# A change to a kernel

A Trainium2 kernel in raw Bass. Each change is traced through the code before it is run; then its result is given, and at the end why.

## The inputs

From the reference program:

~~~python
D_MODEL = 1024
BATCH = 1
SEQ = 512
DEPTH = 2
HEAD_DIM = 64
N_HEADS_A = 8
N_HEADS_B = 8
WIDTH_A = N_HEADS_A * HEAD_DIM
WIDTH_B = N_HEADS_B * HEAD_DIM
DILATED_CONFIGS = ((128, 1), (512, 4), (2048, 16))
SEG = 128
Q_BLOCK = 128
RET_HEADS = 4
RET_QK_DIM = D_MODEL // RET_HEADS
RET_V_DIM = 2 * D_MODEL // RET_HEADS
RET_CHUNK = 128
MLP_HIDDEN = 4 * D_MODEL
RMS_EPS = 1e-6
GN_EPS = 1e-6
EVEN_IN = 3 * WIDTH_A + 3 * WIDTH_B + N_HEADS_B
ODD_IN = 6 * D_MODEL
N_EVEN = (DEPTH + 1) // 2
N_ODD = DEPTH // 2
kernel_name = "hybrid_dilated_fox_retention_trunk"
_drawn_inputs = setup_inputs
def setup_inputs(seed: int = 0) -> dict:
    key = jax.random.key(seed)
    ks = jax.random.split(key, 12)
    f32 = jnp.float32
    out_scale = (2.0 * DEPTH) ** -0.5
    def dense(k, shape, fan_in, scale=1.0):
        return jax.random.normal(k, shape, f32) * (scale * fan_in ** -0.5)
    return {
        "x": jax.random.normal(ks[0], (BATCH, SEQ, D_MODEL), f32),
        "norm_mix_g": 1.0 + 0.02 * jax.random.normal(ks[1], (DEPTH, D_MODEL), f32),
        "norm_ffn_g": 1.0 + 0.02 * jax.random.normal(ks[2], (DEPTH, D_MODEL), f32),
        "even_w_in": dense(ks[3], (N_EVEN, D_MODEL, EVEN_IN), D_MODEL),
        "even_b_f": 2.0 + 0.5 * jax.random.normal(ks[4], (N_EVEN, N_HEADS_B), f32),
        "even_w_out": dense(ks[5], (N_EVEN, WIDTH_A + WIDTH_B, D_MODEL), WIDTH_A + WIDTH_B, out_scale),
        "odd_w_in": dense(ks[6], (N_ODD, D_MODEL, ODD_IN), D_MODEL),
        "odd_w_out": dense(ks[7], (N_ODD, 2 * D_MODEL, D_MODEL), 2 * D_MODEL, out_scale),
        "ffn_w_in": dense(ks[8], (DEPTH, D_MODEL, MLP_HIDDEN), D_MODEL),
        "ffn_w_out": dense(ks[9], (DEPTH, MLP_HIDDEN, D_MODEL), MLP_HIDDEN, out_scale),
        "final_g": 1.0 + 0.02 * jax.random.normal(ks[10], (D_MODEL,), f32),
    }
def setup_inputs(seed=0):
    import zlib
    import numpy as np
    out = dict(_drawn_inputs(seed))
    spreads = {}
    factors = {'norm_mix_g': 3.677, 'norm_ffn_g': 3.289, 'final_g': 2.927}
    for name, (base, spread) in spreads.items():
        noise = np.random.default_rng([zlib.crc32(name.encode()), seed]).standard_normal(out[name].shape)
        drawn = base * np.exp(spread * noise) if base else spread * noise
        out[name] = jnp.asarray(drawn.astype(out[name].dtype))
    for name, factor in factors.items():
        out[name] = (out[name] * factor).astype(out[name].dtype)
    return out
~~~

## The kernel

This version passes the check below. Parts that the changes do not touch are left out, as marked.

~~~python
from contextlib import ExitStack
import numpy as np
import concourse.bass as bass
from concourse import mybir
F32 = mybir.dt.float32
F32R = mybir.dt.float32r
BF16 = mybir.dt.bfloat16
ALU = mybir.AluOpType
ACT = mybir.ActivationFunctionType
P = 128
S = 512
D = 1024
TT = S // P
# ... lines 14 to 18 left out
RH = 4
HID = 4096
CHUNKS = HID // D
EPS = 1e-6
PASSES = ((0, 0), (0, 1), (1, 0))
# ... lines 24 to 29 left out
A11, A12, S1, S4, S2, S3, A22 = ("A11", "A12", "S1", "S4", "S2", "S3", "A22")
# ... lines 31 to 41 left out
W_SLOTS = 3
# ... lines 43 to 51 left out
USE = {key: n for n, key in enumerate(USES)}
# ... lines 53 to 99 left out
def use_slot(use):
    return (use + 2) % W_SLOTS
def a_slot(g, i):
    return (7 * g + i) % A_SLOTS
def use_done(use, t=1):
    return 2 * PRODUCT_COUNT[USES[use]] + t + 1
# ... lines 106 to 155 left out
def out_order(h, j):
    return (j % 2, j // 2) if h == RH - 1 else (j // 4, j % 4)
def trunk(nc, x_in, norm_mix_g, norm_ffn_g, even_w_in, even_b_f, even_w_out, odd_w_in, odd_w_out,
# ... lines 159 to 167 left out
    with ExitStack() as ctx:
# ... lines 169 to 172 left out
        w_slots = [sb(f"w{s}", [P, 2, 4, 512], F32R) for s in range(W_SLOTS)]
# ... lines 174 to 187 left out
        w_slots.append(nc.alloc_sbuf_tensor_at("w_raw", [P, 2, 4, 512], F32R, offset=raw_at + 4 * 4096))
        h_ops = nc.alloc_sbuf_tensor_at("h_ops", [P, 8, 2, 4, 256], F32R, offset=h_at)
        h_f = nc.alloc_sbuf_tensor_at("h_f", [P, 16384], F32, offset=h_at)
        ident = sb("ident", [P, P])
# ... lines 192 to 201 left out
        gn_stats = sb("gn_stats", [P, 4, 6])
        gn_mv = sb("gn_mv", [P, 4, 2])
        gn_var = sb("gn_var", [P, 4])
# ... lines 205 to 234 left out
        H_BLOCK = {A11: 0, A12: 1, A22: 3, S1: 4, S4: 5, S2: 6, S3: 7}
# ... lines 236 to 243 left out
        def a_source(stage, op):
            blocks = a_blocks(stage)
            return {A11: blocks["11"], A12: blocks["12"], A22: blocks["22"], S1: s_tmp, S2: s_tmp, S4: blocks["12"],
# ... lines 247 to 249 left out
        def panel_part(s, a, k):
            return w_slots[PAIRS[s][k // 4]][:, a, k % 4, :]
        def panel_quarter(s, a, c):
            return w_slots[PAIRS[s][c // 2]][:, a, 2 * (c % 2):2 * (c % 2) + 2, :]
        def w_flat(slot, a, half):
            return w_slots[slot][:, a].rearrange("p k n -> p (k n)")[:, 1024 * half:1024 * half + 1024]
# ... lines 256 to 260 left out
        def used(use):
            kind, n, part = USES[use]
            if kind == "qk":
                return (qa_done, n + 1) if part == 0 else (qk_done, 4 * n + 4)
            if kind == "out":
                return out_done, 8 * n + (4 * part + 4 if n < RH - 1 else 7 + part)
            return p_done, use_done(use)
# ... lines 268 to 271 left out
            return hf[:, 4 * b:4 * b + 4, P * tile:P * tile + P]
        def pair_of(first, b):
            return bank[first + b][:, :].rearrange("p (k n) -> p k n", k=2)
        rq_parts = arena_q[:, 4096:8192].rearrange("p (a w k n) -> p a w k n", a=2, w=2, k=2)
        att_parts = arena_q[:, 8192:10752].rearrange("p (a n) -> p a n", a=2)
        att_tmp = gain[:, :].rearrange("p (s n) -> p s n", s=2)
        y_sb = arena[:, 0:2048].rearrange("p (t n) -> p t n", t=TT)
        decay = arena[:, 2048:4096].rearrange("p (h n) -> p h n", h=RH)
        rv_parts = [arena_q[:, o:o + 2048].rearrange("p (t n) -> p t n", t=TT) for o in (4096, 6144)]
        rv_f = arena[:, 6144:8192].rearrange("p (t n) -> p t n", t=TT)
# ... lines 282 to 287 stand in the diff
        lo_split = sem("lo_split")
        job_done = sem("job_done")
        aev = sem("aev")
        lev = sem("lev")
        dev = sem("dev")
        x_landed = [sem(f"x_landed{t}") for t in range(TT)]
        ident_landed = sem("ident_landed")
        const_landed = sem("const_landed")
        wf_landed = sem("wf_landed")
        gain_landed = sem("gain_landed")
# ... lines 298 to 360 left out
        v_lo = sem("v_lo")
        g_ready = sem("g_ready")
        rs_done = sem("rs_done")
        att_prod = sem("att_prod")
        att_hi = sem("att_hi")
        att_ready = sem("att_ready")
        ro_done = sem("ro_done")
        gn_st = sem("gn_st")
        gn_ag = sem("gn_ag")
        gn_v = sem("gn_v")
        gn_r = sem("gn_r")
        y_part = sem("y_part")
        y_ready = sem("y_ready")
        yT_done = sem("yT_done")
        yT_hi = sem("yT_hi")
        yT_lo = sem("yT_lo")
# ... lines 377 to 379 left out
        def _(sp):
            def load_x(t):
                sp.dma_start(x[:, t, :], x_tiles[t]).then_inc(x_landed[t], 16)
            def quarter(n, c, srcs):
# ... lines 384 to 387 left out
                for e, src in enumerate(srcs):
# ... lines 389 to 408 left out
            sp.dma_start(ident[:, :], c_ident).then_inc(ident_landed, 16)
# ... lines 410 to 433 left out
            def tile_free(key, half):
                kind, n, part = key
                if kind == "mlp":
# ... lines 437 to 443 left out
                    elif n == 2 * CHUNKS:
                        split_done({B11: ("out", RH - 1, 0), B21: ("vg", RH - 1, T3), "B12": ("out", RH - 1, 1),
                                    B22: ("vg", RH - 1, T4)}[part], half)
# ... lines 447 to 460 left out
                elif kind == "out" and n < RH - 1:
# ... lines 462 to 512 left out
        def _(pe):
# ... lines 514 to 526 left out
            def first_stage(g, i):
                layer, use = g // CHUNKS, first_use(g, i)
# ... lines 529 to 531 left out
                if g % CHUNKS == 0:
                    if op in (S1, S4, S2, S3):
                        pe.wait_ge(hs_lo, 4 * (norm - 1) + (S1, S4, S2, S3).index(op) + 1)
                    else:
                        pe.wait_ge(hT_lo, ht_count(norm, *{A11: (1, 0), A12: (1, 1), A22: (3, 1)}[op]))
                for b in range(2):
# ... lines 538 to 561 left out
                    for m in range(2):
                        for k in range(4):
                            if b == 0 and m == 0 and k % 2 == 0:
                                pe.wait_ge(m_lo, 2 * use + k // 2 + 1)
# ... lines 566 to 572 left out
            def second_stage(g, i, t):
                first, starts, (dg, before), _, _, _ = PRODUCTS[i]
                use = second_use(g, i)
# ... lines 576 to 585 left out
                for k in range(4):
                    if t == 0 and k % 2 == 0:
                        pe.wait_ge(m_lo, 2 * use + k // 2 + 1)
# ... lines 589 to 698 left out
            def value_part(q, c):
                pe.wait_ge(lo_split, c + 1)
                pe.wait_ge(hT_lo, 2 * q + 1 + c // 2)
                for k in (2 * c, 2 * c + 1):
                    for i, (a, b) in enumerate(PASSES):
# ... lines 704 to 719 left out
            def project(j, k, stat, mov):
                if k == 0:
                    e_job_free(j)
                for i, (a, b) in enumerate(PASSES):
# ... lines 724 to 765 left out
            def beside(steps, jobs_k):
                pieces = 10 * len(steps)
                for i, (j, k) in enumerate(jobs_k):
# ... lines 769 to 790 left out
            def w_ready(use, k):
                if k % 2 == 0:
                    pe.wait_ge(m_lo, 2 * use + k // 2 + 1)
            def qk_part(h, q, part, tokens, waits):
                use = USE["qk", h, part]
                first = ((0, 1, 2, 3) if h else (2, 3, 0, 1))[q]
                for k in range(4):
                    if waits:
                        w_ready(use, k)
                    for i, (a, b) in enumerate(PASSES):
                        stat = w_slots[use_slot(use)][:, a, k, P * q:P * q + P]
                        if tokens is None:
                            mov, dst = h_ops[:, part:part + 3:2, b, k, :], bank[first][:, :].rearrange("p (t n) -> p t n", t=2)
                        else:
                            mov, dst = h_ops[:, part + 2 * tokens, b, k, :], bank[first][:, 256 * tokens:256 * tokens + 256]
# ... lines 806 to 828 left out
            def r_qk(h):
                for part in range(2):
                    for q in range(4):
                        if part == 0 and q < 2:
                            pe.wait_ge(vg_copied[2], 2 * (h - 1) + q + 1)
                        elif part == 0:
                            pe.wait_ge(v_lo, 4 * (h - 1) + q + 1)
# ... lines 836 to 840 left out
            def r_scores(h):
                for s in range(4):
# ... lines 843 to 847 left out
                    for k in range(2):
                        for i, (a, b) in enumerate(PASSES):
# ... lines 850 to 852 left out
                    mm.then_inc(rs_done, 1)
            def value_gate(h, i):
                op, value = FIRST[i]
                use = USE["vg", h, value]
                first = (2, 4, 0, 0, 2, 2, 2)[i]
                if h == 0 and op in (S1, S4, S2, S3):
                    pe.wait_ge(hs_lo, 4 + (S1, S4, S2, S3).index(op) + 1)
                for b in range(2):
# ... lines 861 to 868 left out
                    elif i == 4:
                        pe.wait_ge(vg_copied[0], 2 * h + b + 1)
                    elif i > 4:
                        pe.wait_ge(vg_summed, 6 * h + 2 * (i - 4) + b + 1)
                    for k in range(4):
                        if b == 0:
                            w_ready(use, k)
                        for n, (p, q) in enumerate(PASSES):
                            mm = pe.matmul(bank[first + b][:, :], h_ops[:, H_BLOCK[op], p, k, P * b:P * b + P],
                                           w_slots[use_slot(use)][:, q, k, :],
# ... lines 879 to 894 stand in the diff
                        if k == 0:
# ... lines 896 to 904 stand in the diff
                    elif h < RH - 1:
                        pe.wait_ge(att_prod, 4 * (h + 1) + 4)
# ... lines 907 to 918 stand in the diff
                        turn_xn(3, (j - 4) // 2)
            first_qk()
# ... lines 921 to 927 stand in the diff
                r_scores(h)
                value_gate(h, 0)
# ... lines 930 to 937 stand in the diff
        @block.scalar
        def _(act):
            def split(n, c, slot, first_job=None):
                if first_job is not None:
                    act.wait_ge(job_done, first_job)
                act.wait_ge(raw_landed[c], 32 * n + 32)
                nc.scalar.activation(panel_quarter(slot, 0, c), raw[:, c], ACT.Copy).then_inc(hi_split, 1)
            def square_sum(norm, t):
                if norm == 0:
                    act.wait_ge(x_landed[t], 16)
# ... lines 948 to 970 left out
            def hT_parts(norm, t):
                for b in range(2):
                    act.wait_ge(xnT_done, 8 * norm + 2 * t + b + 1)
                    c = P * token_tile(norm, t)
                    nc.scalar.activation(hT[0][:, 4 * b:4 * b + 4, c:c + P],
                                         bank[4 + 2 * (t % 2) + b][:, :].rearrange("p (k n) -> p k n", k=4),
                                         ACT.Copy).then_inc(hT_hi, 1)
            def h_parts(norm, t):
                for b in range(2):
                    act.wait_ge(xnT_done, 8 * norm + 2 * t + b + 1)
                    src = bank[4 + 2 * (t % 2) + b][:, :].rearrange("p (k n) -> p k n", k=4)
                    if norm == 2 or t < 2 or b == 1:
                        tile = token_tile(norm, t)
                        c = P * (tile % 2)
                        nc.scalar.activation(h_ops[:, 2 * (tile // 2) + b, 0, :, c:c + P], src, ACT.Copy).then_inc(hT_hi, 1)
                    nc.scalar.activation(f32_block(norm, t, b), src, ACT.Copy).then_inc(h_copied, 1)
            def h_sum_hi(norm, op):
                act.wait_ge(s_made, sums_of(norm) + (S1, S2, S4, S3).index(op) + 1)
                nc.scalar.activation(h_ops[:, H_BLOCK[op], 0], a_source("odd" if norm == 2 else 0, op),
                                     ACT.Copy).then_inc(hs_hi, 1)
            def use_hi(key, half):
                use, tile = USE[key], use_tile(key)
                if use < W_SLOTS:
                    act.wait_ge(job_done, JOB_O - 4 * (use == 0))
                else:
                    act.wait_ge(*used(use - W_SLOTS))
# ... lines 997 to 1000 left out
                nc.scalar.activation(w_flat(use_slot(use), 0, half), raws[tile][:, 1024 * half:1024 * half + 1024],
                                     ACT.Copy).then_inc(m_hi, 1)
# ... lines 1003 to 1005 left out
            def w_hi(stage, i, half):
                use_hi(("mlp", stage, VALUES[stage % 2][i]), half)
            def w_hi_both(stage, i):
                w_hi(stage, i, 0)
                w_hi(stage, i, 1)
            def part_copy(g, n, b):
# ... lines 1012 to 1019 left out
                nc.scalar.activation(hidden_part(j, b, tokens), pair_of(first, b), ACT.Copy).then_inc(part_copied[n], 1)
# ... lines 1021 to 1036 left out
            def operand_hi(g, i):
# ... lines 1038 to 1044 left out
                else:
                    act.wait_ge(s_made, sums_of(2 * (g // CHUNKS) + 1) + 4 * (g % CHUNKS + 1) + (S1, S2, S4, S3).index(op) + 1)
                nc.scalar.activation(a_ring[a_slot(g, i)][:, 0], a_source(1, op), ACT.Copy).then_inc(a_hi, 1)
            def mlp(g):
                stage, last = 2 * g, g % CHUNKS == CHUNKS - 1
                if g % CHUNKS == 0:
                    h_sum_hi(2 * (g // CHUNKS) + 1, S1)
                    w_hi_both(stage, 3)
                    h_sum_hi(2 * (g // CHUNKS) + 1, S4)
# ... lines 1054 to 1056 left out
                    w_hi_both(stage, 4)
# ... lines 1058 to 1060 left out
                    w_hi_both(stage, 5)
                    part_copy(g, 2, 0)
                    part_copy(g, 2, 1)
                    w_hi_both(stage, 6)
                    relu(g, 0)
                    square(g, 0)
                else:
                    w_hi_both(stage, 2)
                    part_copy(g, 0, 0)
                    part_copy(g, 0, 1)
                    w_hi_both(stage, 3)
                    w_hi(stage, 4, 0)
                    relu(g, 0)
                    w_hi(stage, 4, 1)
# ... lines 1075 to 1077 left out
                    w_hi_both(stage, 5)
                    part_copy(g, 2, 0)
                    part_copy(g, 2, 1)
                    w_hi_both(stage, 6)
                w_hi_both(stage + 1, 0)
# ... lines 1083 to 1088 left out
                w_hi(stage + 1, 1, 0)
                relu_last(g, 0)
                w_hi(stage + 1, 1, 1)
# ... lines 1092 to 1094 left out
                w_hi_both(stage + 1, 2)
                for i in range(3, 7):
                    operand_hi(g, i)
                    w_hi_both(stage + 1, i)
                if not last:
                    w_hi_both(stage + 2, 0)
                    w_hi_both(stage + 2, 1)
# ... lines 1102 to 1119 left out
            def norm_tiles(norm):
# ... lines 1121 to 1127 left out
                w_hi_both(stage, 1)
                w_hi(stage, 2, 0)
                h_parts(norm, 2)
                w_hi(stage, 2, 1)
# ... lines 1132 to 1145 left out
            nc.scalar.activation(wf_stack[:, :, 0:32].rearrange("p k (a n) -> p k a n", a=4),
                                 wf.rearrange("p k (a n) -> p k a n", a=1).to_broadcast([P, KT, 4, NFOX]),
                                 ACT.Copy).then_inc(wf_hi, 1)
# ... lines 1149 to 1157 left out
            def output_hi(pair):
                act.wait_ge(oT_done, pair + 1)
                nc.scalar.activation(oT[0][:, pair, :], bank[7][:, :], ACT.Copy).then_inc(oT_hi, 1)
            def copy_turned(g, u):
                act.wait_ge(ptT_done, 3 * g + u + 1)
                o, n = OFF[UNITS[u][0]], (512, 384, 384)[u]
                nc.scalar.activation(probT[:, o:o + n], bank[4 + (3 * g + u) % 2][:, 0:n],
                                     ACT.Copy).then_inc(pt_s, 1)
# ... lines 1166 to 1173 left out
            for n, (kind, i) in enumerate(E_PANELS):
                for q in range(4):
# ... lines 1176 to 1178 left out
                    elif q < 2:
                        w_hi(0, 0, q)
                    if kind == "v":
# ... lines 1182 to 1186 left out
                        nc.scalar.activation(v_sb[:, q, :], bank[e_bank(j)][:, :], ACT.Copy).then_inc(aev, 1)
                    if kind == "qk":
# ... lines 1189 to 1193 left out
                        for head, own in enumerate(ROWS):
                            if which == 0:
                                last = nc.scalar.activation(q_stack[own, st, head, :], src[own, :], ACT.Copy,
                                                            scale=HD ** -0.5)
                            else:
                                for rows in ROWS:
                                    last = nc.scalar.activation(k_stack[rows, st, head, :], src[own, :], ACT.Copy)
# ... lines 1201 to 1203 left out
                if n == 0:
                    act.wait_ge(job_done, GATE_JOB + 1)
                    nc.scalar.activation(gate[:, 2, :], bank[GATE_JOB % 2][32:GATE_COLS, :], ACT.Copy
# ... lines 1207 to 1217 left out
            def r_qk_hi(h, q):
                act.wait_ge(qk_done, 4 * h + q + 1)
                src = bank[((0, 1, 2, 3) if h else (2, 3, 0, 1))[q]]
                nc.scalar.activation(rq_parts[:, 0, q // 2, q % 2, :], src[:, :], ACT.Copy).then_inc(qk_hi, 1)
            def r_att_hi(h, s):
                o, n = ATT_OFF[s], S - P * s
                act.wait_ge(att_prod, 4 * h + s + 1)
                nc.scalar.activation(att_parts[:, 0, o:o + n], att_tmp[:, s % 2, 0:n], ACT.Copy).then_inc(att_hi, 1)
            def r_scale(h, t):
                act.wait_ge(gn_r, 4 * h + t + 1)
                act.wait_ge(y_part, 4 * h + t + 1)
                nc.scalar.activation(y_sb[:, t, :], y_sb[:, t, :], ACT.Copy,
# ... lines 1230 to 1238 stand in the diff
                    act.wait_ge(out_done if h else rs_done, 8 * h if h else 4)
                dst, first = ((rv_f[:, b, :], 2), (y_sb[:, 2 + b, :], 0), (y_sb[:, b, :], 0))[n]
                nc.scalar.activation(dst, bank[first + b][:, :], ACT.Copy).then_inc(vg_copied[n], 1)
            def r_v_hi(h, t):
                if t < 2:
                    act.wait_ge(vg_summed, 6 * h + t + 1)
                    src = rv_f[:, t, :]
                else:
                    act.wait_ge(p_done, use_done(USE["vg", h, T4], t - 2))
                    src = bank[t][:, :]
                nc.scalar.activation(rv_parts[0][:, t, :], src, ACT.Copy).then_inc(v_hi, 1)
            def gate_silu(h, t):
                act.wait_ge(vg_summed, 6 * h + 2 + t + 1)
                nc.scalar.activation(y_sb[:, t, :], y_sb[:, t, :], ACT.Silu).then_inc(g_ready, 1)
            def after(h):
                return [("qk", h + 1, 0), ("qk", h + 1, 1)] if h < RH - 1 else [("out", h, 0), ("out", h, 1)]
            def r_head(h):
                vg = [("vg", h, v) for _, v in FIRST]
                if h == 0:
                    h_sum_hi(2, S1)
                    use_hi_both(vg[0])
                    for op in (S4, S2, S3):
# ... lines 1261 to 1267 left out
                else:
                    r_scale(h - 1, 0)
                    r_scale(h - 1, 1)
                    use_hi(vg[0], 0)
                    r_scale(h - 1, 2)
                    use_hi(vg[0], 1)
                    r_scale(h - 1, 3)
# ... lines 1275 to 1281 left out
                    r_turn(h - 1, 0)
                    r_att_hi(h, 3)
                    for k in range(1, 4):
                        r_turn(h - 1, k)
# ... lines 1286 to 1298 left out
                vg_copy(h, 2, 1)
                use_hi_both(vg[6])
                gate_silu(h, 0)
                gate_silu(h, 1)
                use_hi_both(after(h)[0])
                gate_silu(h, 2)
                gate_silu(h, 3)
                use_hi(after(h)[1], 0)
                r_v_hi(h, 2)
                use_hi(after(h)[1], 1)
# ... lines 1309 to 1319 stand in the diff
        @block.vector
        def _(dve):
            def split(n, c, slot):
                dve.wait_ge(hi_split, 4 * n + c + 1)
                nc.vector.tensor_tensor(panel_quarter(slot, 1, c), raw[:, c], panel_quarter(slot, 0, c).bitcast(F32),
                                        ALU.subtract).then_inc(lo_split, 1)
            def variance(norm, t):
                dve.wait_ge(ss_ready, 4 * norm + t + 1)
                if norm == 4 and t == TT - 1:
                    nc.vector.tensor_tensor(ssum[:, t:t + 1], ssum[:, t:t + 1], ssum[:, 0:1],
                                            ALU.add).then_inc(sum_joined, 1)
                    dve.wait_ge(sum_joined, 1)
                nc.vector.tensor_scalar(var[:, t:t + 1], ssum[:, t:t + 1], 1.0 / D, EPS, ALU.mult,
                                        ALU.add).then_inc(var_ready, 1)
            def normed(norm, t):
                if t == 0:
                    dve.wait_ge(gain_landed, 16 * (norm + 1))
                dve.wait_ge(rstd_ready, 4 * norm + t + 1)
                if norm < 4 and t >= 2:
                    dve.wait_ge(xnT_done, 8 * norm + 2 * (t - 2) + 2)
                if norm == 4 and t >= 2:
                    dve.wait_ge(out_saved[t % 2], 16)
                halves = 2 if norm == 4 and t == TT - 1 else 1
                for f in range(halves):
                    c = slice(f * D // halves, (f + 1) * D // halves)
                    nc.vector.scalar_tensor_tensor(out=xn_of(norm)[:, t % 2, c], in0=x[:, token_tile(norm, t), c], scalar=rstd[:, t:t + 1],
                                                   in1=gain[:, c], op0=ALU.mult, op1=ALU.mult).then_inc(xn_ready, 1)
            def hT_parts(norm, t):
                for b in range(2):
# ... lines 1349 to 1351 left out
                    nc.vector.tensor_tensor(hT[1][:, 4 * b:4 * b + 4, c:c + P],
                                            bank[4 + 2 * (t % 2) + b][:, :].rearrange("p (k n) -> p k n", k=4),
                                            hi, ALU.subtract).then_inc(hT_lo, 1)
            def h_parts(norm, t):
                for b in range(2):
                    if norm == 2 or t < 2 or b == 1:
# ... lines 1358 to 1361 left out
                        nc.vector.tensor_tensor(h_ops[:, block, 1, :, c:c + P], f32_block(norm, t, b),
                                                h_ops[:, block, 0, :, c:c + P].bitcast(F32),
                                                ALU.subtract).then_inc(hT_lo, 1)
            def residual(parity, f, t, jobs_done):
                dve.wait_ge(job_done, jobs_done)
                v = x[:, t, 512 * f:512 * f + 512]
                nc.vector.tensor_tensor(v, bank[parity][:, :], v, ALU.add).then_inc(dev, 1)
            def use_lo(key, half):
                use = USE[key]
                dve.wait_ge(m_hi, 2 * use + half + 1)
                nc.vector.tensor_tensor(w_flat(use_slot(use), 1, half),
                                        raws[use_tile(key)][:, 1024 * half:1024 * half + 1024],
                                        w_flat(use_slot(use), 0, half).bitcast(F32), ALU.subtract).then_inc(m_lo, 1)
# ... lines 1375 to 1377 left out
            def w_lo(stage, i, half):
                use_lo(("mlp", stage, VALUES[stage % 2][i]), half)
            def norm_of(t):
                variance(0, t)
                normed(0, t)
# ... lines 1383 to 1396 left out
            nc.vector.tensor_copy(ident_bf[:, :], ident[:, :]).then_inc(consts_made, 1)
            nc.vector.tensor_copy(causal_bf[:, :], causal).then_inc(consts_made, 1)
            dve.wait_ge(wf_hi, 1)
            nc.vector.tensor_tensor(wf_stack[:, :, 32:GATE_COLS], wf, wf_stack[:, :, 0:NFOX].bitcast(F32),
                                    ALU.subtract).then_inc(wf_lo, 1)
            def logits(h, u):
# ... lines 1403 to 1413 left out
                for tb in UNITS[u]:
# ... lines 1415 to 1417 left out
                    nc.vector.tensor_tensor_reduce(
                        out=prob[:, h % 2, OFF[tb]:OFF[tb] + n], in0=bank[2 + (3 * h + u) % 2][:, col:col + n],
                        in1=tab, scale=-1.0, scalar=BIG, op0=ALU.add, op1=ALU.min,
# ... lines 1421 to 1426 left out
            def normalise(pair):
# ... lines 1428 to 1436 left out
                nc.vector.tensor_tensor(o_sb.rearrange("p (k n) -> p k n", k=8),
                                        bank[6][:, :].rearrange("p (k n) -> p k n", k=8),
                                        rden[:, :].rearrange("p (k o) -> p k o", o=1).to_broadcast([P, 8, HD]),
                                        ALU.mult).then_inc(o_norm, 1)
            def output_lo(pair):
                dve.wait_ge(oT_hi, pair + 1)
                nc.vector.tensor_tensor(oT[1][:, pair, :], bank[7][:, :], oT[0][:, pair, :].bitcast(F32),
                                        ALU.subtract).then_inc(oT_lo, 1)
# ... lines 1445 to 1454 left out
            for n, (kind, i) in enumerate(E_PANELS):
                for q in range(4):
# ... lines 1457 to 1459 left out
                    if kind == "qk":
# ... lines 1461 to 1463 left out
                        for head, own in enumerate(ROWS):
                            if which == 0:
                                last = nc.vector.scalar_tensor_tensor(
                                    out=q_stack[ROWS[1 - head], st, head, :], in0=src[own, :], scalar=HD ** -0.5,
                                    in1=q_stack[own, st, head, :].bitcast(F32), op0=ALU.mult, op1=ALU.subtract)
                            else:
                                last = nc.vector.tensor_tensor(k_lo[own, st, head, :], src[own, :],
                                                               k_stack[own, st, head, :].bitcast(F32), ALU.subtract)
                        last.then_inc(lev, 1)
                    if kind == "out":
# ... lines 1474 to 1478 left out
                        elif q < 2:
                            w_lo(0, 0, q)
                    if kind == "out" and i == 1:
                        variance(1, q)
                        normed(1, q)
                        if q == TT - 1:
                            w_lo(0, 1, 0)
                            w_lo(0, 1, 1)
# ... lines 1487 to 1493 left out
                if n == 0:
                    dve.wait_ge(gate_low, 1)
                    nc.vector.scalar_tensor_tensor(out=gate[:, 0, :], in0=bank[GATE_JOB % 2][0:NFOX, :],
                                                   scalar=bias_f[:, 0:1], in1=gate[:, 2, :], op0=ALU.add,
                                                   op1=ALU.add).then_inc(dev, 1)
                    dve.wait_ge(dev, 1)
                    nc.vector.scalar_tensor_tensor(out=gate[:, 1, :], in0=gate[:, 0, :], scalar=-1.0, in1=gate[:, 0, :],
                                                   op0=ALU.mult, op1=ALU.max).then_inc(gate_abs, 1)
# ... lines 1502 to 1504 left out
                    nc.vector.tensor_tensor_scan(negc, gate[:, 1, :], gate[:, 3, :], 0.0, ALU.add,
                                                 ALU.subtract).then_inc(negc_ready, 1)
            h_parts(1, TT - 1)
            def operand_sum(stage, count, which):
                a = a_blocks(stage)
                if which == S1:
                    nc.vector.tensor_tensor(s_tmp, a["21"], a["22"], ALU.subtract).then_inc(s_made, 1)
                elif which == S2:
                    dve.wait_ge(s_made, count + 1)
                    nc.vector.tensor_tensor(s_tmp, s_tmp, a["11"], ALU.subtract).then_inc(s_made, 1)
                elif which == S4:
                    dve.wait_ge(s_made, count + 2)
                    nc.vector.tensor_tensor(a["12"], a["12"], s_tmp, ALU.add).then_inc(s_made, 1)
                else:
                    dve.wait_ge(s_made, count + 3)
                    nc.vector.tensor_tensor(a["21"], a["11"], a["21"], ALU.subtract).then_inc(s_made, 1)
# ... lines 1521 to 1527 left out
            def h_sum_lo(norm, op):
                dve.wait_ge(hs_hi, 4 * (norm - 1) + (S1, S4, S2, S3).index(op) + 1)
                nc.vector.tensor_tensor(h_ops[:, H_BLOCK[op], 1], a_source("odd" if norm == 2 else 0, op),
                                        h_ops[:, H_BLOCK[op], 0].bitcast(F32), ALU.subtract).then_inc(hs_lo, 1)
            def hidden_sum(g, n, b):
# ... lines 1533 to 1537 left out
                nc.vector.tensor_tensor(v, v, pair_of(other, b), ALU.add if n == 0 else ALU.subtract).then_inc(h_summed, 1)
            def hidden_operand_sum(g, which):
                if which == S1:
# ... lines 1541 to 1548 left out
                elif which == S4:
# ... lines 1550 to 1552 left out
            def operand_lo(g, i):
                dve.wait_ge(a_hi, 7 * g + i + 1)
                slot = a_ring[a_slot(g, i)]
                nc.vector.tensor_tensor(slot[:, 1], a_source(1, SECOND[i][0]), slot[:, 0].bitcast(F32),
                                        ALU.subtract).then_inc(a_lo, 1)
            def add_product(g, i, t):
# ... lines 1559 to 1564 left out
                if PRODUCTS[i][5]:
                    nc.vector.tensor_tensor(v, v, product, ALU.subtract).then_inc(p_added, 1)
                else:
                    nc.vector.tensor_tensor(v, product, v, ALU.add).then_inc(p_added, 1)
            def w_lo_both(stage, i):
                w_lo(stage, i, 0)
                w_lo(stage, i, 1)
            def mlp(g):
                stage, last, start = 2 * g, g % CHUNKS == CHUNKS - 1, 2 * (g // CHUNKS) + 1
                if g % CHUNKS == 0:
                    h_sum(start, S1)
                    w_lo_both(stage, 2)
                    h_sum_lo(start, S1)
                    h_sum(start, S2)
                    h_sum(start, S4)
                    w_lo(stage, 3, 0)
                    h_sum_lo(start, S4)
                    w_lo(stage, 3, 1)
# ... lines 1583 to 1597 left out
                if g % CHUNKS == 0:
                    hidden_sum(g, 1, 0)
                    w_lo(stage, 6, 0)
                    hidden_sum(g, 1, 1)
                    w_lo(stage, 6, 1)
# ... lines 1603 to 1609 left out
                hidden_operand_sum(g, S1)
# ... lines 1611 to 1615 left out
                hidden_operand_sum(g, S4)
# ... lines 1617 to 1636 left out
                if not last:
                    w_lo(stage + 2, 0, 0)
                    add_product(g, 5, 0)
                    w_lo(stage + 2, 0, 1)
# ... lines 1641 to 1646 left out
                variance(norm, 0)
                add_product(g, 5, 0)
                normed(norm, 0)
                variance(norm, 1)
                add_product(g, 5, 1)
                normed(norm, 1)
# ... lines 1653 to 1659 left out
                else:
                    variance(norm, 2)
                    normed(norm, 2)
                add_product(g, 6, 1)
                if norm == 2:
                    use_lo(("qk", 0, 1), 1)
                    variance(norm, 2)
                    normed(norm, 2)
                variance(norm, 3)
                normed(norm, 3)
# ... lines 1670 to 1674 left out
            def r_qk_lo(h, q):
# ... lines 1676 to 1678 left out
                nc.vector.tensor_tensor(lo, src[:, :], hi.bitcast(F32), ALU.subtract).then_inc(qk_lo, 1)
            def att_product(h, s):
# ... lines 1681 to 1684 left out
                if s >= 2:
                    dve.wait_ge(att_ready, 4 * h + s - 1)
                elif h:
                    dve.wait_ge(att_ready, 4 * h)
                dve.wait_ge(rs_done, 4 * h + s + 1)
                nc.vector.tensor_tensor(att_tmp[:, s % 2, 0:n], bank[s % 2][:, 0:n], decay[:, h, 0:n],
                                        ALU.mult).then_inc(att_prod, 1)
            def att_low(h, s):
                o, n = ATT_OFF[s], S - P * s
                dve.wait_ge(att_hi, 4 * h + s + 1)
                nc.vector.tensor_tensor(att_parts[:, 1, o:o + n], att_tmp[:, s % 2, 0:n],
                                        att_parts[:, 0, o:o + n].bitcast(F32), ALU.subtract).then_inc(att_ready, 1)
            def r_norm(h):
                def stats(t):
                    nc.vector.bn_stats(gn_stats[:, t, :], bank[4 + t][:, :]).then_inc(gn_st, 1)
                def aggregate(t):
                    nc.vector.bn_aggr(gn_mv[:, t, :], gn_stats[:, t, :]).then_inc(gn_ag, 1)
                dve.wait_ge(ro_done, 4 * h + 1)
                stats(0)
                dve.wait_ge(ro_done, 4 * h + 2)
                dve.wait_ge(gn_st, 4 * h + 1)
                stats(1)
                aggregate(0)
                for t in range(4):
                    dve.wait_ge(gn_ag, 4 * h + t + 1)
                    if t < 2:
                        dve.wait_ge(ro_done, 4 * h + t + 3)
                        dve.wait_ge(gn_st, 4 * h + t + 2)
                        stats(t + 2)
                    if t == 2:
                        dve.wait_ge(gn_st, 4 * h + 4)
                    nc.vector.tensor_scalar(gn_var[:, t:t + 1], gn_mv[:, t, 1:2], EPS, None, ALU.add).then_inc(gn_v, 1)
                    if t < 3:
                        aggregate(t + 1)
                    dve.wait_ge(g_ready, 4 * h + t + 1)
# ... lines 1720 to 1725 stand in the diff
                                        ALU.subtract).then_inc(yT_lo, 1)
            def r_add(h, j):
                f, t = out_order(h, j)
                dve.wait_ge(out_done, 8 * h + j + 1)
                v = x[:, t, 512 * f:512 * f + 512]
                nc.vector.tensor_tensor(v, bank[j % 2][:, :], v, ALU.add).then_inc(dev, 1)
            def vg_sum(h, n, b):
                dve.wait_ge(vg_copied[(0, 2, 1)[n]], 2 * h + b + 1)
                dve.wait_ge(p_done, use_done(USE["vg", h, FIRST[(1, 4, 5)[n]][1]], b))
                v, first = ((rv_f[:, b, :], 4), (y_sb[:, b, :], 2), (y_sb[:, 2 + b, :], 2))[n]
                nc.vector.tensor_tensor(v, v, bank[first + b][:, :], ALU.add if n == 0 else ALU.subtract
                                        ).then_inc(vg_summed, 1)
            def r_v_lo(h, t):
                dve.wait_ge(v_hi, 4 * h + t + 1)
                src = rv_f[:, t, :] if t < 2 else bank[t][:, :]
                nc.vector.tensor_tensor(rv_parts[1][:, t, :], src, rv_parts[0][:, t, :].bitcast(F32),
                                        ALU.subtract).then_inc(v_lo, 1)
            def after(h):
                return [("qk", h + 1, 0), ("qk", h + 1, 1)] if h < RH - 1 else [("out", h, 0), ("out", h, 1)]
            def r_head(h):
                vg = [("vg", h, v) for _, v in FIRST]
                if h == 0:
                    h_sum(2, S1)
                    h_sum_lo(2, S1)
                    h_sum(2, S2)
                    h_sum(2, S4)
                    use_lo_both(vg[0])
                    h_sum_lo(2, S4)
# ... lines 1754 to 1759 left out
                else:
                    r_norm(h - 1)
# ... lines 1762 to 1773 left out
                if h:
                    r_turn(h - 1, 0)
                att_low(h, 3)
                if h:
                    for k in range(1, 4):
                        r_turn(h - 1, k)
                    r_add(h - 1, 0)
                    use_lo(vg[1], 0)
                    r_add(h - 1, 1)
                    use_lo(vg[1], 1)
                    r_add(h - 1, 2)
                    r_add(h - 1, 3)
                    use_lo(vg[2], 0)
                    r_add(h - 1, 4)
                    use_lo(vg[2], 1)
                    for j in range(5, 8):
                        r_add(h - 1, j)
# ... lines 1791 to 1797 left out
                r_v_lo(h, 1)
                use_lo_both(vg[5])
                vg_sum(h, 1, 0)
                use_lo_both(vg[6])
                vg_sum(h, 1, 1)
                use_lo_both(after(h)[0])
                vg_sum(h, 2, 0)
                vg_sum(h, 2, 1)
                use_lo(after(h)[1], 0)
                r_v_lo(h, 2)
                use_lo(after(h)[1], 1)
# ... lines 1809 to 1819 stand in the diff
                if f == 1:
                    variance(3, t)
                    normed(3, t)
                    if t == TT - 1:
                        w_lo(2 * CHUNKS, 1, 0)
                        w_lo(2 * CHUNKS, 1, 1)
                    if t >= 1:
                        h_parts(3, t - 1)
            h_parts(3, TT - 1)
            for g in range(CHUNKS, 2 * CHUNKS):
                mlp(g)
        @block.gpsimd
        def _(pool):
# ... lines 1833 to 1849 left out
            for head, own in enumerate(ROWS):
                nc.gpsimd.memset(k_lo[ROWS[1 - head], :, head, :].bitcast(F32), 0.0).then_inc(k_zeros, 1)
                pool.wait_ge(k_zeros, head + 1)
            for h in range(8):
# ... lines 1854 to 1857 left out
                nc.gpsimd.tensor_scalar(table[:, h % 2, :], delta, -(2.0 ** -(h + 1)), None,
                                        ALU.mult).then_inc(table_tmp, 1)
                pool.wait_ge(table_tmp, h + 1)
                nc.gpsimd.tensor_tensor(table[:, h % 2, :], table[:, h % 2, :], lncount,
                                        ALU.add).then_inc(table_ready, 1)
# ... lines 1863 to 1870 left out
            def add_tile(value, half, dst, src):
                part = slice(1024 * half, 1024 * half + 1024)
                pool.dma_start(raws[dst][:, part], raws[src][:, part], accum_op=ALU.add).then_inc(t_made[value][half], 16)
# ... lines 1874 to 1909 left out
            def gn_inv_std(h):
                for t in range(4):
                    pool.wait_ge(gn_v, 4 * h + t + 1)
                    nc.gpsimd.tensor_tensor(gn_rstd[:, t:t + 1], gn_var[:, t:t + 1], half_neg[:, :],
                                            ALU.pow).then_inc(gn_r, 1)
            for h in range(RH):
# ... lines 1916 to 1918 left out
            pool.wait_ge(att_ready, 4 * RH)
# ... lines 1920 to 1925 left out
def constants():
# ... lines 1927 to 1933 left out
    gamma = 1.0 - 2.0 ** (-5.0 - np.arange(RH, dtype=np.float32))
# ... lines 1935 to 1953 left out
~~~

## The check

Each version is built for the chip and then run in the instruction-level simulator with its race detector on. The run must end, and the outputs must be finite and agree with the reference within bounds. A version can fail by a data race, a semaphore race, a deadlock, NaN or inf, wrong values, a read of memory that it has not written, or a refusal by the build. The simulator fills memory that was never written with NaN and refuses most reads of bytes that still belong to an earlier tile.

## Change 1, to the kernel above

~~~diff
--- before.py
+++ after.py
@@ -282,6 +282,8 @@
         ATT_OFF = (0, 512, 896, 1152)
         oT = [arena_r[:, 0:8, :], arena_r[:, 8:16, :]]
         yT = rv_parts
+        yT_last = [h_ops[:, H_BLOCK[op]].rearrange("p q k n -> p (q k n)").rearrange("p (k n) -> p k n", k=4)
+                   for op in (S1, S4)]
         bank = [ctx.enter_context(nc.psum_tensor(f"bank{i}", [P, 512], F32)) for i in range(8)]
         raw_landed = [sem(f"raw_landed{c}") for c in range(4)]
         hi_split = sem("hi_split")
@@ -879,16 +881,15 @@
                                            start=(i < 3 and k == 0 and n == 0), stop=(k == 3 and n == 2),
                                            skip_group_check=True)
                     mm.then_inc(p_done, 1)
-            def r_values(h):
-                for t in range(4):
-                    pe.wait_ge(att_ready, 4 * h + t + 1)
-                    for s in range(t + 1):
-                        pe.wait_ge(v_lo, 4 * h + s + 1)
-                        o = ATT_OFF[s] + P * (t - s)
-                        for i, (a, b) in enumerate(PASSES):
-                            mm = pe.matmul(bank[4 + t][:, :], att_parts[:, a, o:o + P], rv_parts[b][:, s, :],
-                                           start=(s == 0 and i == 0), stop=(s == t and i == 2))
-                    mm.then_inc(ro_done, 1)
+            def r_values(h, t):
+                pe.wait_ge(att_ready, 4 * h + t + 1)
+                for s in range(t + 1):
+                    pe.wait_ge(v_lo, 4 * h + s + 1)
+                    o = ATT_OFF[s] + P * (t - s)
+                    for i, (a, b) in enumerate(PASSES):
+                        mm = pe.matmul(bank[4 + t][:, :], att_parts[:, a, o:o + P], rv_parts[b][:, s, :],
+                                       start=(s == 0 and i == 0), stop=(s == t and i == 2))
+                mm.then_inc(ro_done, 1)
             def r_turn(h):
                 for k in range(4):
                     for t in range(4):
@@ -896,9 +897,17 @@
                             pe.wait_ge(y_ready, 4 * h + t + 1)
                         mm = pe.transpose(bank[4 + k][:, P * t:P * t + P], y_sb[:, t, P * k:P * k + P], ident[:, :])
                     mm.then_inc(yT_done, 1)
+            def last_turn(t):
+                pe.wait_ge(y_ready, 4 * (RH - 1) + t + 1)
+                for k in range(4):
+                    mm = pe.transpose(bank[4 + t][:, P * k:P * k + P], y_sb[:, t, P * k:P * k + P], ident[:, :])
+                mm.then_inc(yT_done, 1)
             def r_out(h):
+                y = yT if h < RH - 1 else yT_last
                 for j in range(8):
                     f, t = out_order(h, j)
+                    if h == RH - 1 and j in (2, 4):
+                        last_turn(j // 2 + 1)
                     use = USE["out", h, f]
                     if j >= 2:
                         pe.wait_ge(dev, DEV_O + 8 * h + j - 1)
@@ -907,12 +916,14 @@
                     else:
                         pe.wait_ge(vg_copied[2], 2 * h + j + 1)
                     for k in range(4):
-                        if j == 0:
+                        if h < RH - 1 and j == 0:
                             pe.wait_ge(yT_lo, 4 * h + k + 1)
+                        elif h == RH - 1 and f == 0 and k == 0:
+                            pe.wait_ge(yT_lo, 4 * h + t + 1)
                         if t == 0:
                             w_ready(use, k)
                         for i, (a, b) in enumerate(PASSES):
-                            mm = pe.matmul(bank[j % 2][:, :], yT[a][:, k, P * t:P * t + P], w_slots[use_slot(use)][:, b, k, :],
+                            mm = pe.matmul(bank[j % 2][:, :], y[a][:, k, P * t:P * t + P], w_slots[use_slot(use)][:, b, k, :],
                                            start=(k == 0 and i == 0), stop=(k == 3 and i == 2))
                     mm.then_inc(out_done, 1)
                     if h == RH - 1 and j in (4, 6):
@@ -921,7 +932,8 @@
             r_scores(0)
             for i in range(7):
                 value_gate(0, i)
-            r_values(0)
+            for t in range(4):
+                r_values(0, t)
             for h in range(1, RH):
                 r_qk(h)
                 r_turn(h - 1)
@@ -930,8 +942,10 @@
                 r_out(h - 1)
                 for i in range(1, 7):
                     value_gate(h, i)
-                r_values(h)
-            r_turn(RH - 1)
+                for t in range(4):
+                    r_values(h, t)
+                    if h == RH - 1 and t >= 2:
+                        last_turn(t - 2)
             r_out(RH - 1)
             for g in range(CHUNKS, 2 * CHUNKS):
                 mlp(g)
@@ -1230,9 +1244,12 @@
                                      scale=gn_rstd[:, t:t + 1]).then_inc(y_ready, 1)
             def r_turn(h, k):
                 act.wait_ge(yT_done, 4 * h + k + 1)
-                if h < RH - 1:
-                    act.wait_ge(rs_done, 4 * (h + 1) + 4)
+                act.wait_ge(rs_done, 4 * (h + 1) + 4)
                 nc.scalar.activation(yT[0][:, k, :], bank[4 + k][:, :], ACT.Copy).then_inc(yT_hi, 1)
+            def last_turn(t):
+                act.wait_ge(yT_done, 4 * (RH - 1) + t + 1)
+                nc.scalar.activation(yT_last[0][:, :, P * t:P * t + P],
+                                     bank[4 + t][:, :].rearrange("p (k n) -> p k n", k=4), ACT.Copy).then_inc(yT_hi, 1)
             def vg_copy(h, n, b):
                 act.wait_ge(p_done, use_done(USE["vg", h, FIRST[(0, 2, 3)[n]][1]], b))
                 if n == 0:
@@ -1309,11 +1326,16 @@
                 r_v_hi(h, 3)
             for h in range(RH):
                 r_head(h)
-            w_hi_both(2 * CHUNKS, 0)
-            for t in range(4):
-                r_scale(RH - 1, t)
-            for k in range(4):
-                r_turn(RH - 1, k)
+            r_scale(RH - 1, 0)
+            r_scale(RH - 1, 1)
+            last_turn(0)
+            w_hi(2 * CHUNKS, 0, 0)
+            r_scale(RH - 1, 2)
+            w_hi(2 * CHUNKS, 0, 1)
+            last_turn(1)
+            r_scale(RH - 1, 3)
+            last_turn(2)
+            last_turn(3)
             norm_tiles(3)
             for g in range(CHUNKS, 2 * CHUNKS):
                 mlp(g)
@@ -1720,6 +1742,44 @@
                     nc.vector.scalar_tensor_tensor(out=y_sb[:, t, :], in0=bank[4 + t][:, :], scalar=gn_mv[:, t, 0:1],
                                                    in1=y_sb[:, t, :], op0=ALU.subtract,
                                                    op1=ALU.mult).then_inc(y_part, 1)
+            def last_norm():
+                h = RH - 1
+                def stats(t):
+                    dve.wait_ge(ro_done, 4 * h + t + 1)
+                    nc.vector.bn_stats(gn_stats[:, t, :], bank[4 + t][:, :]).then_inc(gn_st, 1)
+                def spread(t):
+                    dve.wait_ge(gn_st, 4 * h + t + 1)
+                    nc.vector.bn_aggr(gn_mv[:, t, :], gn_stats[:, t, :]).then_inc(gn_ag, 1)
+                    dve.wait_ge(gn_ag, 4 * h + t + 1)
+                    nc.vector.tensor_scalar(gn_var[:, t:t + 1], gn_mv[:, t, 1:2], EPS, None, ALU.add).then_inc(gn_v, 1)
+                def gated(t):
+                    dve.wait_ge(g_ready, 4 * h + t + 1)
+                    nc.vector.scalar_tensor_tensor(out=y_sb[:, t, :], in0=bank[4 + t][:, :], scalar=gn_mv[:, t, 0:1],
+                                                   in1=y_sb[:, t, :], op0=ALU.subtract,
+                                                   op1=ALU.mult).then_inc(y_part, 1)
+                def turned_lo(t):
+                    dve.wait_ge(yT_hi, 4 * h + t + 1)
+                    nc.vector.tensor_tensor(yT_last[1][:, :, P * t:P * t + P],
+                                            bank[4 + t][:, :].rearrange("p (k n) -> p k n", k=4),
+                                            yT_last[0][:, :, P * t:P * t + P].bitcast(F32), ALU.subtract).then_inc(yT_lo, 1)
+                stats(0)
+                spread(0)
+                stats(1)
+                gated(0)
+                spread(1)
+                stats(2)
+                gated(1)
+                spread(2)
+                turned_lo(0)
+                stats(3)
+                gated(2)
+                spread(3)
+                turned_lo(1)
+                w_lo(2 * CHUNKS, 0, 0)
+                gated(3)
+                w_lo(2 * CHUNKS, 0, 1)
+                turned_lo(2)
+                turned_lo(3)
             def r_turn(h, k):
                 dve.wait_ge(yT_hi, 4 * h + k + 1)
                 nc.vector.tensor_tensor(yT[1][:, k, :], bank[4 + k][:, :], yT[0][:, k, :].bitcast(F32),
@@ -1809,11 +1869,7 @@
                 r_v_lo(h, 3)
             for h in range(RH):
                 r_head(h)
-            r_norm(RH - 1)
-            w_lo(2 * CHUNKS, 0, 0)
-            w_lo(2 * CHUNKS, 0, 1)
-            for k in range(4):
-                r_turn(RH - 1, k)
+            last_norm()
             for j in range(8):
                 f, t = out_order(RH - 1, j)
                 r_add(RH - 1, j)
~~~

### Trace

1. The hunks in order:
 - Names: `yT_last` views `h_ops` blocks 4 (S1) and 5 (S4) as [P, 4, 512].
 - PE `r_values(h, t)` handles one tile per call, banks 4 to 7, incrementing `ro_done`.
 - PE `last_turn(t)` transposes `y_sb` tile t into bank 4+t, incrementing `yT_done`. `r_out` picks `y` and calls `last_turn` at j = 2 and 4 for the last head.
 - PE `r_out` changes its `yT_lo` wait for the last head and its stationary operand.
 - PE driver: for h = 3, `last_turn(0)` follows `r_values(3, 2)` and `last_turn(1)` follows `r_values(3, 3)`. The final `r_turn` goes.
 - ACT: `r_turn` waits on `rs_done` always, and `last_turn(t)` writes `yT_last[0]`. The tail interleaves scales, turns and `w_hi` halves.
 - DVE: `last_norm()` replaces `r_norm(3)`, two `w_lo` halves and four `r_turn` calls. The `r_add` loop follows it.

2. The view. One block is `[P, 2, 4, 256]`, which is 2048 elements per partition. The two rearranges give k=4, n=512, so tile t and feature block k select `[:, k, 128t:128t+128]`. A transposed `y_sb[:, t, P*k:P*k+P]` sits at bank columns 128k. ACT's bank view `p (k n)` with k=4 has n=128, matching the destination slice. The layout agrees with what `y[a][:, k, P * t:P * t + P]` reads. The write is a 4-byte ACT or DVE write from PSUM to SBUF, and DVE has only one PSUM input.

3. Could `yT_last` overwrite gate operands still in use? Its first write waits for `yT_done` 13, whose transposes PE issues after every `value_gate(3, i)`. The Trainium skill's TensorE page says matmuls start and complete in program order, so the reads of blocks 4 and 5 are over. Whether `f32_block` for norm 3 touches those blocks depends on omitted lines and remains open.

4. Bank reuse by the first turn. Does `last_turn(0)` write bank 4 while `gated(0)` reads it? PE waits `y_ready` ≥ 13. ACT's `r_scale(3, 0)` gives that after `gn_r` 13 and `y_part` 13, and `gated(0)` increments `y_part` to 13. Thus DVE has finished with bank 4. The same chain with values 14, 15 and 16 covers banks 5, 6 and 7.

5. DVE statistics. `stats(0)` waits `ro_done` 13, `spread(0)` waits `gn_st` 13 before `bn_aggr`, then `gn_ag` 13 before `tensor_scalar`. `gated(0)` reads `gn_mv[:, 0, 0:1]` after that same `gn_ag` wait. For t = 3 the values are 16 throughout. Each same-engine producer of a statistic is waited for. Pool's `gn_inv_std` consumes `gn_v` 13 to 16 in the same order.

6. Bank reuse after output. `turn_xn(3, 0)` comes after job j=4 and, by the `h_parts` indices, uses banks 4 and 5. By then PE has waited `yT_lo` 13 at j=0, 14 at j=2 and 15 at j=4, so both low parts of banks 4 and 5 are read. The turn after j=6 uses banks 6 and 7, following `yT_lo` 16 at j=6. These are ordered.

7. PE order for the last head. `out_order(3, j)` gives `(j % 2, j // 2)`:
 - j=0: f=0, t=0, waiting `yT_lo` 13.
 - j=1: f=1, t=0.
 - j=2: first `last_turn(2)` (from `j // 2 + 1`), then `pe.wait_ge(dev, DEV_O + 8 * h + j - 1)`.
 - j=3: the same kind of `dev` wait, one higher.
 - j=4: `last_turn(3)`.
 - j=6: uses t=3, with no new turn.
 So the transpose of tile 3 lies behind the `dev` waits of j=2 and j=3 on PE's queue.

8. Who supplies the j=2 wait? The threshold is DEV_O + 24 + 2 - 1 = DEV_O + 25. The printed odd-layer increment is in `r_add`, eight per head: heads 0 to 2 supply 24. The definition of DEV_O is left out. Its meaning is fixed by use: job j overwrites `bank[j % 2]`, last read by `r_add(h, j - 2)`, and for h=0, j=2 the threshold is DEV_O + 1, the first add. So DEV_O + 25 is met by `r_add(3, 0)`. A smaller base would leave bank 0 unprotected from job 2 in every head.

9. When does DVE reach `r_add(3, 0)`? The tail is `last_norm()`, then `for j in range(8)` with `r_add(RH - 1, j)`. The last two calls of `last_norm` are `turned_lo(2)` and `turned_lo(3)`. The latter executes `dve.wait_ge(yT_hi, 4 * h + t + 1)`, that is `yT_hi` ≥ 16. No `r_add` of head 3 stands before it.

10. Who brings `yT_hi` to 16? There is one increment per ACT turn: heads 0 to 2 give 12, and ACT's `last_turn(0)` to `last_turn(3)` give 13 to 16. The sixteenth needs `act.wait_ge(yT_done, 4 * (RH - 1) + t + 1)`, which is `yT_done` ≥ 16. PE increments `yT_done` once per turn: 12 from earlier heads, 13 and 14 during the values, 15 at j=2, 16 only at j=4.

11. Can anything break the loop? PE at j=2 needs `r_add(3, 0)`. DVE needs `yT_hi` 16 first. ACT needs `yT_done` 16 first. PE gives that only after j=2 and j=3. Semaphore waits sit in each engine's own program order, and the DVE queue is strict FIFO per the skill's TensorE page, so `r_add` cannot pass `turned_lo(3)`. Tile 2 escapes because its transpose is ahead of the `dev` wait in j=2; tile 3 does not. The cycle closes on every schedule.

12. Remaining places. ACT's unconditional `rs_done` wait in `r_turn` is now used only for h < 3, since the tail no longer calls it, so it asks for no head 4. The `w_hi` and `w_lo` halves of the panel for stage 8 still come in order 0, 1, with each low half waiting for its `m_hi`. Neither disturbs the cycle or precedes it with a fault.

13. Forecast. Whether the `h_ops` overlap with norm 3's data is a fault is undetermined by the printed lines, and it would lie after j=4, beyond the blocked point. The certain fault is the cycle PE (`dev` at j=2) → DVE (`yT_hi` 16) → ACT (`yT_done` 16) → PE (`last_turn(3)` at j=4). The run is expected to stop there, in the last head's output projection.

Verdict before the run: it deadlocks (chance of passing: 3 in 100).

### Result

The version deadlocked.

~~~text
DeadlockException: Deadlock detected!
simulate(): machine quiescent with 12 timeline(s) still parked — deadlock:
  Core 0: PE waits for DVE, DVE waits for ACT, ACT waits for PE.
  Core 0: PE is stuck at I-6764 (EventSemaphore, just before kernel.py:926): dev (Sem109) is 33 and must be >= 34. DVE I-13102 (TensorTensor, kernel.py:1791) would add 1, but comes 1 instruction after I-13100, where DVE is stuck; 7 more instructions would add to it.
  Core 0: DVE is stuck at I-13100 (TensorTensor, kernel.py:1762): yT_hi (Sem214) is 15 and must be >= 16. ACT I-10740 (Activation, kernel.py:1251) would add 1, but ACT is stuck at it.
  Core 0: ACT is stuck at I-10740 (Activation, kernel.py:1251): yT_done (Sem213) is 15 and must be >= 16. PE I-6794 (Matmult, kernel.py:903) would add 1, but comes 28 instructions after I-6764, where PE is stuck.
  Core 0: SP is stuck at I-526 (EventS
~~~

## Trying a fix

Step 11 found this cycle: PE holds at `dev` 33 of 34, DVE in `turned_lo(3)` at `yT_hi` 15 of 16, ACT in `last_turn(3)` at `yT_done` 15 of 16. The fix puts the transpose of tile 3 ahead of the `dev` wait of j=2. The SP line is cut.

~~~diff
--- before.py
+++ after.py
@@ -907,6 +907,6 @@
                 for j in range(8):
                     f, t = out_order(h, j)
-                    if h == RH - 1 and j in (2, 4):
-                        last_turn(j // 2 + 1)
+                    if h == RH - 1 and j in (1, 2):
+                        last_turn(j + 1)
                     use = USE["out", h, f]
                     if j >= 2:
~~~

Tiles 2 and 3 are now transposed before any `dev` wait of `r_out(3)`. Their `y_ready` 15 and 16 need only `ro_done` 16 and earlier turns, so DVE can reach `r_add(3, 0)`. Each tile still has its own bank and turn order is unchanged. The remaining risk is a fault hidden behind j=2: the `h_ops` view against norm 3's data, or an SP wait, both resting on left-out lines. Chance of passing: 83 in 100.

The patched version passed the check.

The run confirms that both turns ahead of job 2 break the cycle; it was not run on a chip. The patch cures it, but job 2 now stands behind tile 3's `y_ready` wait, which the change had placed after jobs 2 and 3. Moving tile 2's turn ahead of job 1 was not needed to break the cycle, since at j=2 it already stood before the `dev` wait; moving tile 3's turn alone was not run. "need only `ro_done` 16 and earlier turns" is false: `gated(3)` also waits for `g_ready` 16 and follows `w_lo(2 * CHUNKS, 0, 0)`. The forecast's remaining risk was a guess at left-out lines.

## Why change 1 failed

The rule comes from the code and the message: a wait cannot be met by an increment queued behind it, on its own engine or through a chain of waits on others. In the earlier kernel all four turns preceded `r_out(RH - 1)`, so no turn depended on a residual add of that head. The Trainium skill's TensorE page gives VectorE and ScalarE strict FIFO queues and keeps TensorE's matmuls in program order, so a chip would hang too (not run).

The trace in hindsight. The forecast was right, and steps 7 to 11 decided it. Step 8 inferred the base of `dev` from its use because DEV_O is left out; the message agrees. Its 34 gives DEV_O = 9, its count of 33 is that plus the 24 adds of heads 0 to 2, and I-13102 with the seven further adders it counts makes the eight adds of head 3. Step 3's doubt about `f32_block` rested on left-out lines, and the deadlock does not settle it. The patched version keeps `yT_last`, and the simulator found no fault in its use of `h_ops`.

To carry over. When a producer such as a transpose is moved behind other work on its queue, list the waits now ahead of it, and check that the engine meeting them is not itself held earlier by that producer's result, directly or through another engine.
